# A change to a kernel

A Trainium2 kernel in Tile for eight cores. Each change is traced through the code before it is run; then its result is given, and at the end why.

## The inputs

From the reference program:

~~~python
D_MODEL = 2048
BATCH = 1
SEQ = 512
DEPTH = 1
DEC_BATCH = 1
DEC_SEQ = 256
PAST_LEN = 128
MIX_WIDTH = D_MODEL
F_WIDTH = MIX_WIDTH // 2
F_GROUPS = 8
F_CH = F_WIDTH // F_GROUPS
A_WIDTH = MIX_WIDTH - F_WIDTH
HEAD_DIM = 64
N_Q_HEADS = A_WIDTH // HEAD_DIM
N_KV_HEADS = 4
GQA_GROUP = N_Q_HEADS // N_KV_HEADS
KV_WIDTH = N_KV_HEADS * HEAD_DIM
IN_WIDTH = F_WIDTH + A_WIDTH + 2 * KV_WIDTH
WINDOW = 128
BLOCK = 128
ROPE_THETA = 10000.0
D_FF = 4 * D_MODEL
EPS = 1e-6
NEG_INF = -1e30
kernel_name = "hymba_fnet_swa_encoder"
_drawn_inputs = setup_float32
def setup_float32(seed: int = 0) -> dict:
    key = jax.random.key(0)
    ks = jax.random.split(key, 16)
    f32 = jnp.float32
    nrm = lambda k, shape, s: jax.random.normal(k, shape, f32) * s
    return {
        'x_prompt': nrm(ks[0], (BATCH, SEQ, D_MODEL), 1.0),
        'x_sample': nrm(ks[1], (DEC_BATCH, DEC_SEQ, D_MODEL), 1.0),
        'ln_mix_g': 1.0 + nrm(ks[2], (DEPTH, D_MODEL), 0.02),
        'w_in': nrm(ks[3], (DEPTH, D_MODEL, IN_WIDTH), D_MODEL ** -0.5),
        'w_fourier': nrm(ks[4], (DEPTH, F_GROUPS, F_CH, F_CH), F_CH ** -0.5),
        'attn_sink': nrm(ks[5], (DEPTH, N_Q_HEADS), 0.5),
        'out_norm_fourier_g': 1.0 + nrm(ks[6], (DEPTH, F_WIDTH), 0.02),
        'out_norm_attn_g': 1.0 + nrm(ks[7], (DEPTH, A_WIDTH), 0.02),
        'w_out': nrm(ks[8], (DEPTH, MIX_WIDTH, D_MODEL), MIX_WIDTH ** -0.5),
        'ln_mlp_g': 1.0 + nrm(ks[9], (DEPTH, D_MODEL), 0.02),
        'w_up': nrm(ks[10], (DEPTH, D_MODEL, D_FF), D_MODEL ** -0.5),
        'w_down': nrm(ks[11], (DEPTH, D_FF, D_MODEL), D_FF ** -0.5),
        'ln_final_g': 1.0 + nrm(ks[12], (D_MODEL,), 0.02),
    }
def setup_float32(seed=0):
    import zlib
    import numpy as np
    out = dict(_drawn_inputs(seed))
    spreads = {}
    factors = {'attn_sink': 8.0,
     'out_norm_fourier_g': 5.141,
     'out_norm_attn_g': 5.351,
     'ln_mlp_g': 3.671,
     'ln_final_g': 2.914}
    for name, (base, spread) in spreads.items():
        noise = np.random.default_rng([zlib.crc32(name.encode()), seed]).standard_normal(out[name].shape)
        drawn = base * np.exp(spread * noise) if base else spread * noise
        out[name] = __import__('jax').numpy.asarray(drawn.astype(out[name].dtype))
    for name, factor in factors.items():
        out[name] = (out[name] * factor).astype(out[name].dtype)
    return out
def setup_inputs():
    return {k: jnp.asarray(v).astype(jnp.bfloat16) for k, v in setup_float32(0).items()}
~~~

## The kernel

This version passes the check below. Parts that the changes do not touch are left out, as marked.

~~~python
import contextlib
import ml_dtypes
import numpy as np
import concourse.bass as bass
from concourse import mybir
BF = mybir.dt.bfloat16
F32 = mybir.dt.float32
ALU = mybir.AluOpType
ACT = mybir.ActivationFunctionType
AX = mybir.AxisListType
D = 2048
EPS = 1e-6
ALL8 = ("core_a", "core_b", "hbm")
def input_shard_spec():
    return {
        "w_up": (None, None, ALL8),
        "w_down": (None, ALL8, None),
        "w_out": (None, None, ALL8),
        "w_fourier": (None, ALL8, None, None),
        "attn_sink": (None, ALL8),
        "out_norm_fourier_g": (None, ALL8),
        "out_norm_attn_g": (None, ALL8),
        "ln_mlp_g": (None, ALL8),
    }
def _tables():
# ... lines 26 to 33 left out
    a = np.arange(512, dtype=np.float32)[None, :] * np.tile(inv, 4)[:, None].astype(np.float32)
    rope = np.stack([np.cos(a), np.sin(a)], axis=1)
# ... lines 36 to 42 left out
    kdup = np.zeros((128, 128), np.float32)
    kdup[:64, :64] = np.eye(64)
    kdup[:64, 64:] = np.eye(64)
    krot = np.zeros((128, 128), np.float32)
    krot[:64, :64] = r
    krot[:64, 64:] = r
    ident = np.eye(128)
# ... lines 50 to 52 left out
    small = np.concatenate([ident, rot, kdup, krot, mprev, mnext, cc.reshape(128, 256)], axis=1)
# ... lines 54 to 56 left out
class Plan:
    LAT = {"pe": 0.2, "dve": 0.2, "act": 0.2, "pool": 0.25, "dma": 1.5, "net": 1.0, "evt": 0.0}
    def __init__(self, pools):
        self.pools, self.tasks, self.writers, self.readers = pools, [], {}, {}
    def add(self, eng, dur, fn, r=(), w=(), al=None, pri=50):
        engs = eng if isinstance(eng, dict) else {eng: dur}
        i, deps = len(self.tasks), set()
        for key in r:
            deps.update(self.writers.get(key, ())[-1:])
        for key in w:
            deps.update(self.readers.get(key, ()))
            deps.update(self.writers.get(key, ())[-1:])
        for key in r:
            self.readers.setdefault(key, []).append(i)
        for key in w:
            self.writers.setdefault(key, []).append(i)
            if key not in r:
                self.readers[key] = [] if al is None else self.readers.get(key, [])
        self.tasks.append(dict(i=i, engs=engs, fn=fn, deps=deps, al=al, r=list(r), w=list(w), pri=pri))
# ... lines 76 to 133 left out
def kernel(tc, ins, outs):
    nc = tc.nc
    G = [list(range(8))]
    cs_np, rope_np, small_np, blk_np = _tables()
    cs_d = nc.inline_tensor(cs_np, name="t_cs")
    rope_d = nc.inline_tensor(rope_np, name="t_rope")
    small_d = nc.inline_tensor(small_np, name="t_small")
    blk_d = nc.inline_tensor(blk_np, name="t_blk")
    pid = nc.partition_id()
    SEQ = {
# ... lines 144 to 146 left out
    with contextlib.ExitStack() as es:
# ... lines 148 to 151 left out
        PS = {}
        def alloc(pool, key):
            if pool == "tp":
                PS[key] = pp[pool].tile([128, 8, 128], BF, name="ps_" + key, tag="tp")
            else:
                PS[key] = pp[pool].tile([128, 512], F32, name="ps_" + key, tag=pool)
        def ctile(shape, name, dt=BF):
            return cp.tile(shape, dt, name=name)
        def stile(shape, name, dt=F32):
            return st.tile(shape, dt, name=name)
        small = ctile([128, small_np.shape[1]], "small")
        ident, rot, kdup, krot, mprev, mnext = (small[:, i * 128 : (i + 1) * 128] for i in range(6))
# ... lines 164 to 166 left out
        wup = ctile([128, 16, 1024], "wup")
# ... lines 168 to 170 left out
        g_ownf = ctile([128, 4], "g_own", F32)
# ... lines 172 to 177 left out
        ones = ctile([128, 128], "ones")
        mhalf = ctile([128, 8], "mhalf", F32)
        uT = ctile([128, 8, 512], "uT")
# ... lines 181 to 186 left out
        dgm = ctile([128, 8, 128], "dgm")
# ... lines 188 to 192 left out
        junk2 = ctile([128, 256], "junk2")
# ... lines 194 to 203 left out
        win = wdn[:, 2:5, :].rearrange("p a n -> p (a n)").rearrange("p (c n) -> p c n", c=16)
        ropet, R1S, R1P = views(wdn, 5, 1024, 256, 512)
        rope = ropet.rearrange("p (a n) -> p a n", a=2)
# ... lines 207 to 212 left out
        B = dict(R1S=R1S, R1P=R1P, z0P=z0P, z1P=z1P, z2P=z2P, z0S=z0S, z1S=z1S, z2S=z2S, qS=qS, kS=kS, qP=qP, kP=kP, vS=vS, vP=vP, q1S=q1S, q1P=q1P,
                 abS=abS, abP=abP, ofS=ofS, oaS=oaS, ofP=ofP, oaP=oaP, t1P=t1P, t2P=t2P, t1S=t1S, t2S=t2S,
                 sq0P=sq0P, sq1P=sq1P, sq0S=sq0S, sq1S=sq1S)
        xown = wup[0:64, 14:16, :].rearrange("p c n -> p (c n)")
        sp = stile([128, 1], "sp")
        spg = stile([128, 8, 1], "spg")
        rown = stile([64, 8], "rown")
        for k, q in SEQ.items():
            N, nt = q["N"], q["nt"]
            q["W"] = 2 * N + 2 * nt
            q["xT"] = ctile([128, 16, N], "xT" + k)
            q["mix"] = ctile([128, q["W"]], "mix" + k)
            q["mg"] = ctile([128, 8, q["W"]], "mg" + k)
            q["x1g"] = ctile([128, 2, N], "x1g" + k)
            q["x1"] = ctile([128, 2, N], "x1" + k)
            q["hg"] = ctile([128, 8, 2, N], "hg" + k)
            q["x1n"] = ctile([128, nt, 256], "x1n" + k)
            q["x1f"] = ctile([128, nt, 256], "x1f" + k)
            q["r2"] = stile([128, nt], "r2" + k)
            q["ss"] = stile([128, nt], "ss" + k)
            q["ssh"] = stile([128, 2, nt], "ssh" + k)
            q["r1"] = stile([128, nt], "r1" + k)
            q["rm"] = stile([128, 2 * nt], "rm" + k)
            fx = q["hg"][:].rearrange("p r c n -> p (r c n)")
            fm = q["mg"][:].rearrange("p r n -> p (r n)")
            fu = wup[:].rearrange("p c n -> p (c n)")
            q["ga"] = [fx[:, i * D : (i + 1) * D] for i in range(nt)]
            q["rs"] = [fm[:, i * D : (i + 1) * D] for i in range(nt)]
            q["xo"] = xo = 0 if k == "S" else 2
            q["xt"] = [fu[:, (i + xo) * D : (i + xo + 1) * D] for i in range(nt)]
        shared = [spg[:]]
        for k, q in SEQ.items():
            shared += [q["mg"][:], q["hg"][:], q["x1f"][:]]
        cc_ctx = es.enter_context(tc.collective(replica_groups=G, shared_outs=shared, sems=21))
        sem_i = [0]
        def bcast(dst, src, **kw):
            sem = cc_ctx.sems[sem_i[0]]
            sem_i[0] += 1
            inc = cc_ctx.remote_dma_broadcast_einops(dst, src, remote_sem=sem, **kw)
            cc_ctx.wait_inc(sem, inc, acquire=[dst])
        nc.vector.memset(ones[:], 1.0)
        nc.vector.memset(mhalf[:], -0.5)
        nc.vector.memset(epsf[:], EPS)
        nc.vector.memset(sp[:], 0.0)
        for t in (qS, qP):
            nc.vector.memset(t[64:128, :], 0.0)
        for t in (q1S, q1P):
# ... lines 260 to 271 left out
        P = Plan(npool)
        add = P.add
        w_in = ins["w_in"]
        kv = pid // 2
        wsrc = w_in[0, :, :].rearrange("(c p) n -> p c n", p=128)
        SYNC = mybir.DependencyInfo(mybir.DependencyClass.Sync, mybir.DependencyReason.DATA)
        chainl = []
        def spaced(dma):
            chainl.append(dma)
            if len(chainl) > 2:
                tc.add_manual_dep(dma.ins, chainl[-3].ins.name, SYNC, reason="spaced loads")
        def copy(e, dst, src):
            (nc.vector.tensor_copy if e == "dve" else nc.scalar.copy)(dst, src)
        def mulc(e, dst, src, ap):
            if e == "dve":
                nc.vector.tensor_scalar(dst, src, ap, None, ALU.mult)
            else:
                nc.scalar.mul(dst, src, ap)
        def tt(dst, a, b, op=ALU.mult):
            nc.vector.tensor_tensor(dst, a, b, op)
        firstl = []
        def spaced3(dma):
            firstl.append(dma)
            if len(firstl) > 4:
                tc.add_manual_dep(dma.ins, firstl[-4].ins.name, SYNC, reason="spaced loads")
        def load(dur, dst, src, w, pri=0):
            add("dma", dur, lambda e: spaced3(nc.sync.dma_start(out=dst, in_=src)), w=w, pri=pri)
        def load_x(k, t):
            q = SEQ[k]
            load(1.58, q["xt"][t], q["x"][0, t * 128 : (t + 1) * 128, :], [f"wu{t + q['xo']}"])
        def load_win(lo, n, src0, name, dur):
            load(dur, win[:, :, lo : lo + n], wsrc[:, :, bass.ds(src0, n)], [f"{name}{c}" for c in range(4)])
        def load_own():
            load(0.8, xown, ins["x_prompt"][0, bass.ds(pid * 64, 64), :], ["wu7"])
        def load_kv():
            add("dma", 2.9, lambda e: (spaced3(nc.sync.dma_start(out=win[:, :, 256:320], in_=wsrc[:, :, bass.ds(kv * 64 + 2048, 64)])),
                                       spaced3(nc.sync.dma_start(out=win[:, :, 320:384], in_=wsrc[:, :, bass.ds(kv * 64 + 2304, 64)]))),
                w=[f"w2c{c}" for c in range(4)], pri=0)
            load(0.7, small[:, 128:], small_d[:, 128:], ["small"])
            load(0.75, rope, rope_d[:, :].rearrange("p (a n) -> p a n", a=2), ["rope"])
        def load_f():
            load_win(0, 128, pid * 128, "w0c", 2.9)
        load_x("S", 0)
        load_own()
        load_x("S", 1)
        load_win(128, 128, pid * 128 + 1024, "w1c", 2.9)
        load_x("P", 0)
        load_x("P", 1)
        load_kv()
        load_f()
        load_x("P", 2)
        load_x("P", 3)
        load(1.6, cs, cs_d[:, :].rearrange("p (a c n) -> p a c n", a=2, c=2), ["cs"])
        load(3.2, wout[:], ins["w_out"][0, :, :].rearrange("(c p) n -> p c n", p=128), ["wout"])
        add("dma", 0.2, lambda e: nc.sync.dma_start(out=blk[:], in_=blk_d[:, :]), w=["blk"], pri=1)
        def rstd(name, dst, dkey, src, skey, n, width, pri, np_=128):
            t = stile([np_, width], "t" + name)
            add("dve", 0.08, lambda e: nc.vector.tensor_scalar(t[:], src, 1.0 / n, EPS, ALU.mult, ALU.add), r=skey, w=["t" + name], pri=pri)
            add("pool", 0.4 + 0.15 * width, lambda e: nc.gpsimd.tensor_tensor(dst, t[:], mhalf[0:np_, 0:width], ALU.pow), r=["t" + name], w=[dkey], pri=pri)
        def trans_x(k, t, pri):
            q = SEQ[k]
            xt, xk = q["xt"][t], f"wu{t + q['xo']}"
            for h in range(2):
                key = f"tp{k}{t}{h}"
                def mm(e, h=h, key=key):
                    for c in range(8):
                        nc.tensor.transpose(PS[key][:, c, :], xt[:, (8 * h + c) * 128 : (8 * h + c + 1) * 128], ident)
                add("pe", 0.55, mm, r=[xk], w=[key], al=("tp", key), pri=pri)
                add({"dve": 0.6, "act": 0.9}, 0, lambda e, h=h, key=key: copy(e, q["xT"][:, 8 * h : 8 * h + 8, t * 128 : (t + 1) * 128], PS[key][:]), r=[key], w=[f"xT{k}{h}{t}"], pri=pri)
            junk = uT[:, 0:4, :].rearrange("p c n -> p (c n)")
            for h in range(2 if k == "S" else 0):
                sl = slice(1024 * h, 1024 * h + 1024)
                add("act", 1.05, lambda e, h=h, sl=sl: nc.scalar.activation(junk[:, sl], xt[:, sl], ACT.Square, accum_out=q["ssh"][:, h, t : t + 1]), r=[xk], w=[f"ssh{k}{t}{h}"], pri=pri + 2)
        def diag(dst, r, n):
            i_ = ident.rearrange("p (o n) -> p o n", o=1).to_broadcast([128, n, 128])
            r_ = r.rearrange("p (j o) -> p j o", o=1).to_broadcast([128, n, 128])
            tt(dst, i_, r_)
        def stat_x(k, pri, hf=0):
            q = SEQ[k]
            n = f"{k}{hf}"
            ts, cols = slice(2 * hf, 2 * hf + 2), slice(256 * hf, 256 * hf + 256)
            add("dve", 0.07, lambda e: tt(q["ss"][:, ts], q["ssh"][:, 0, ts], q["ssh"][:, 1, ts], ALU.add), r=[f"ssh{k}{t}{h}" for t in (2 * hf, 2 * hf + 1) for h in range(2)], w=["ss" + n], pri=pri)
            rstd("r1" + n, q["r1"][:, ts], "r1" + n, q["ss"][:, ts], ["ss" + n], D, 2, pri)
            add("dve", 0.34, lambda e: diag(dgm[:, 0:2, :], q["r1"][:, ts], 2), r=["r1" + n], w=["dgm"], pri=pri)
            key = "r" + n
            add("pe", 0.13, lambda e: nc.tensor.matmul(PS[key][:, 0:256], lhsT=ones[:], rhs=dgm[:, 0:2, :], start=True, stop=True), r=["dgm"], w=[key], al=("sm", key), pri=pri)
            add({"dve": 0.33, "act": 0.28}, 0, lambda e: copy(e, B["R1" + k][:, cols], PS[key][:, 0:256]), r=[key], w=["R1" + n], pri=pri)
        def stat_p(pri):
            junk = uT[0:64, 0:4, :].rearrange("p c n -> p (c n)")
            add("act", 1.9, lambda e: nc.scalar.activation(junk, xown, ACT.Square, accum_out=sp[0:64, :]), r=["wu7"], w=["sp"], pri=pri)
            add("net", 0.1, lambda e: bcast(spg[:], sp[:], repeat="R p n -> S p R n"), r=["sp"], w=["spg"], pri=-1)
            rstd("r1P", rown[:], "r1P", spg[0:64, :, 0], ["spg"], D, 8, pri, 64)
            dg = dgm[0:64, 0:4, :].rearrange("p a (b n) -> p (a b) n", b=2)
            def fd(e):
                i_ = ident[0:64, 0:64].rearrange("p (o n) -> p o n", o=1).to_broadcast([64, 8, 64])
                tt(dg, i_, rown[:].rearrange("p (j o) -> p j o", o=1).to_broadcast([64, 8, 64]))
            add("dve", 0.6, fd, r=["r1P"], w=["dgm"], pri=pri)
            add("pe", 0.27, lambda e: nc.tensor.matmul(PS["rP"][:], lhsT=ones[0:64, :], rhs=dgm[0:64, 0:4, :], start=True, stop=True), r=["dgm"], w=["rP"], al=("sm", "rP"), pri=pri)
            add({"dve": 0.6, "act": 0.5}, 0, lambda e: copy(e, R1P, PS["rP"][:]), r=["rP"], w=["R1P0", "R1P1"], pri=pri)
        def event(t, key):
            add("evt", t, lambda e: None, w=[key])
        def scale_win(m, pri, engs):
            for g in range(4):
                def f(e, g=g):
                    if e == "pool":
                        w = win[:, 4 * g : 4 * g + 4, m * 128 : (m + 1) * 128]
                        gb = gT[:, 4 * g : 4 * g + 4].rearrange("p (c o) -> p c o", o=1).to_broadcast([128, 4, 128])
                        nc.gpsimd.tensor_tensor(w, w, gb, ALU.mult)
                    else:
                        for c in range(4 * g, 4 * g + 4):
                            w = win[:, c, m * 128 : (m + 1) * 128]
                            mulc(e, w, w, gT[:, c : c + 1])
                add(engs, 0, f, r=["gT", f"w{m}c{g}"], w=[f"w{m}c{g}"], pri=pri)
        def channel_dft():
            for a in range(2):
                key = f"cw{a}"
                add("pe", 0.1, lambda e, a=a, key=key: nc.tensor.matmul(PS[key][:, 0:128], lhsT=cc[:, a * 128 : (a + 1) * 128], rhs=wf[:], start=True, stop=True), r=["start2", "small"], w=[key], al=("sm", key), pri=6)
                add("act", 0.16, lambda e, a=a, key=key: nc.scalar.mul(cw[:, a * 128 : (a + 1) * 128], PS[key][:, 0:128], 1.0 if a == 0 else -1.0), r=[key], w=["cw"], pri=6)
        def zproj(k, m, pri, hf=0):
            q = SEQ[k]
            key = f"z{m}{k}{hf}p"
            cols = slice(256 * hf, 256 * hf + 256)
            for g in range(4):
                def f(e, g=g):
                    for c in range(4 * g, 4 * g + 4):
                        nc.tensor.matmul(PS[key][:, 0:256], lhsT=win[:, c, m * 128 : (m + 1) * 128], rhs=q["xT"][:, c, cols], start=(c == 0), stop=(c == 15))
                add("pe", 0.525, f, r=[f"w{m}c{g}"] + [f"xT{k}{g // 2}{t}" for t in (2 * hf, 2 * hf + 1)], w=[key], al=("mm", key) if g == 0 else None, pri=pri)
            add("dve", 0.33, lambda e: tt(B[f"z{m}{k}"][:, cols], PS[key][:, 0:256], B["R1" + k][:, cols]), r=[key, f"R1{k}{hf}"], w=[f"z{m}{k}"], pri=pri)
        def sumsq(k, src, skey, slot, pri):
            q = SEQ[k]
            N, nt = q["N"], q["nt"]
            sq, key = B[f"sq{slot}{k}"], f"ss{slot}{k}"
            add("dve", 0.06 + 0.00055 * N, lambda e: tt(sq, src, src), r=[skey], w=[f"sq{slot}{k}"], pri=pri)
            def f(e):
                for t in range(nt):
                    nc.tensor.matmul(PS[key][:, t : t + 1], lhsT=sq[:, t * 128 : (t + 1) * 128], rhs=ones[:, 0:1], start=True, stop=True)
            add("pe", 0.03 * nt, f, r=[f"sq{slot}{k}"], w=[key], al=("sm", key), pri=pri)
            add("dve", 0.07, lambda e: nc.vector.tensor_copy(q["mix"][:, 2 * N + slot * nt : 2 * N + (slot + 1) * nt], PS[key][:, 0:nt]), r=[key], w=[f"mix{slot}s{k}"], pri=pri)
        def fourier(k, pri):
            q = SEQ[k]
            N, nt = q["N"], q["nt"]
            ab = B["ab" + k].rearrange("p (t n) -> p t n", t=nt)
            zf, zk = B["z0" + k], "z0" + k
            if k == "P":
                def fz(e):
                    tt(zuP[:, 0:256], zf[:, 0:256], zf[:, 256:512], ALU.add)
                    tt(zuP[:, 256:512], zf[:, 0:256], zf[:, 256:512], ALU.subtract)
                add("dve", 0.4, fz, r=["z0P"], w=["zuP"], pri=pri)
                zs, zk = zuP, "zuP"
            else:
                zs = zf
            for t in range(0, nt, 2):
                key = f"ab{k}{t}"
                def f(e, t=t, key=key):
                    for i in range(2):
                        nc.tensor.matmul(PS[key][:, i * 256 : (i + 1) * 256], lhsT=zs[:, (t + i) * 128 : (t + i + 1) * 128], rhs=cw[:], start=True, stop=True)
                add("pe", 0.26, f, r=[zk, "cw"], w=[key], al=("mm", key), pri=pri)
                add({"act": 0.48, "dve": 0.6}, 0, lambda e, t=t, key=key: copy(e, ab[:, t : t + 2, :].rearrange("p t n -> p (t n)"), PS[key][:]), r=[key], w=[f"ab{k}s{t}"], pri=pri)
            key = "of" + k + "p"
            for u in range(nt // 2):
                def f(e, u=u):
                    for t in range(2):
                        for a in range(2):
                            nc.tensor.matmul(PS[key][:, 256 * u : 256 * u + 256], lhsT=ab[:, 2 * u + t, a * 128 : (a + 1) * 128], rhs=cs[:, a, t, u : 512 : 2], start=(t == 0 and a == 0), stop=(a == 1 and t == 1))
                add("pe", 0.525, f, r=[f"ab{k}s{2 * u}", "cs"], w=[key], al=("mm", key) if u == 0 else None, pri=pri)
            of = B["of" + k]
            add("act", 0.08 + 0.0008 * N, lambda e: nc.scalar.mul(of.rearrange("p (n u) -> p n u", u=nt // 2), PS[key][:, 0:N].rearrange("p (u n) -> p n u", u=nt // 2), float(q["dft"])), r=[key], w=["of" + k], pri=pri)
            sumsq(k, of, "of" + k, 0, pri)
            add({"dve": 0.06 + 0.0004 * N, "act": 0.08 + 0.0008 * N}, 0, lambda e: mulc(e, q["mix"][:, 0:N], of, g_ownf[:, 0:1]), r=["of" + k, "g_own"], w=["mix0" + k], pri=pri)
        def ropes(k, pri):
            q = SEQ[k]
            N, nt = q["N"], q["nt"]
            t1, t2 = B["t1" + k], B["t2" + k]
            big, bf = 0.06 + 0.00106 * N, 0.06 + 0.00055 * N
            def combine(o, plain, pkey, rkey, big2):
                engs = {"dve": big2, "pool": 0.1 + 0.002 * N} if o == "q" else {"dve": big2}
                add(engs, 0, lambda e: (nc.gpsimd if e == "pool" else nc.vector).tensor_tensor(t2, plain(), rope[:, 0, 0:N], ALU.mult), r=[pkey, "rope"], w=["t2" + k], pri=pri)
                add("dve", big, lambda e: tt(t1, PS[rkey][:, 0:N], rope[:, 1, 0:N]), r=[rkey, "rope"], w=["t1" + k], pri=pri)
                if o == "k":
                    add("dve", bf, lambda e: tt(B["k" + k], t1, t2, ALU.add), r=["t1" + k, "t2" + k], w=["k" + k], pri=pri)
                else:
                    def fq(e):
                        tt(B["q" + k][0:64, :], t1[0:64, :], t2[0:64, :], ALU.add)
                        tt(B["q1" + k][64:128, :], t1[64:128, :], t2[64:128, :], ALU.add)
                    add("dve", 2 * bf, fq, r=["t1" + k, "t2" + k], w=["q" + k], pri=pri)
            zq, zkv = B["z1" + k], B["z2" + k]
            key = "rq" + k
            add("pe", 0.000513 * N, lambda e: nc.tensor.matmul(PS["rq" + k][:, 0:N], lhsT=rot, rhs=zq, start=True, stop=True), r=["z1" + k, "small"], w=[key], al=("sm", key), pri=pri)
            combine("q", lambda: zq, "z1" + k, key, bf)
            add("pe", 0.000513 * N, lambda e: nc.tensor.matmul(PS["rk" + k][:, 0:N], lhsT=kdup, rhs=zkv, start=True, stop=True), r=["z2" + k], w=["rk" + k], al=("sm", "rk" + k), pri=pri)
            add("pe", 0.000513 * N, lambda e: nc.tensor.matmul(PS["rl" + k][:, 0:N], lhsT=krot, rhs=zkv, start=True, stop=True), r=["z2" + k], w=["rl" + k], al=("sm", "rl" + k), pri=pri)
            combine("k", lambda: PS["rk" + k][:, 0:N], "rk" + k, "rl" + k, big)
            v = B["v" + k].rearrange("p (t a n) -> p t a n", t=nt, a=4)[:, :, 0:4:3, :]
            def f(e):
                for t in range(nt):
                    nc.tensor.transpose(PS["pv" + k][:, t, :], zkv[:, t * 128 : (t + 1) * 128], ident)
            add("pe", 0.06 * nt, f, r=["z2" + k], w=["pv" + k], al=("tp", "pv" + k), pri=pri)
            add({"act": 0.1 + 0.1 * nt, "dve": 0.1 + 0.12 * nt}, 0, lambda e: copy(e, v, PS["pv" + k][:, 0:nt, 64:128].rearrange("p t (o n) -> p t o n", o=1).to_broadcast([128, nt, 2, 64])), r=["pv" + k], w=["v" + k], pri=pri)
        def attention(k, pri):
# ... lines 471 to 473 left out
            for b in range(nt):
# ... lines 475 to 481 left out
                i = f"{k}{b}"
                def f(e, i=i, b=b, lo=lo, hi=hi, nk=nk):
                    for h in range(2):
                        key = f"s{i}{h}"
                        sc = PS[key]
                        nc.tensor.matmul(sc[:, 0:nk], lhsT=qr[h][:, b * 128 : (b + 1) * 128], rhs=kr[:, lo * 128 : (hi + 1) * 128], start=True, stop=False)
                        if lo < b:
                            nc.tensor.matmul(sc[:, 0:128], lhsT=ident, rhs=mprev, start=False, stop=(hi == b))
                        if hi > b:
                            nc.tensor.matmul(sc[:, nk - 128 : nk], lhsT=ident, rhs=mnext, start=False, stop=True)
# ... lines 492 to 495 left out
                def fn(e, mx=mx, negm=negm, es_=es_):
                    nc.vector.scalar_tensor_tensor(negm[:], mx[:], -0.125, nsink[:], ALU.mult, ALU.min)
                    tt(es_[:], negm[:], sinkf[:], ALU.add)
# ... lines 499 to 502 left out
                add("act", 0.1, lambda e, es_=es_: nc.scalar.activation(es_[:], es_[:], ACT.Exp), r=["es" + i], w=["es" + i], pri=pri)
                def fd(e, den=den, rec=rec, sums=sums, es_=es_):
                    tt(den[:], sums[:], es_[:], ALU.add)
                    nc.vector.reciprocal(rec[:], den[:])
                add("dve", 0.3, fd, r=["es" + i, f"sum{i}0", f"sum{i}1"], w=["rec" + i], pri=pri)
                def fp(e, pr=pr, rec=rec, nk=nk):
                    for h in range(2):
                        nc.vector.tensor_scalar(pr[:, h, 0:nk], pr[:, h, 0:nk], rec[:, h : h + 1], None, ALU.mult)
# ... lines 511 to 517 left out
                add({"act": 0.08 + 0.2 * nb, "dve": 0.06 + 0.14 * nb}, 0, lambda e, pt_sb=pt_sb, nb=nb, key=key: copy(e, pt_sb[:, 0 : 2 * nb, :], PS[key][:, 0 : 2 * nb, :]), r=[key], w=[ptk], pri=pri)
                def fv(e, pt_sb=pt_sb, nb=nb, lo=lo, b=b):
                    for h in range(2):
                        for j in range(nb):
# ... lines 522 to 527 left out
        def send_mix(k):
            q = SEQ[k]
            add("net", 0.0115 * q["N"], lambda e: bcast(q["mg"][:], q["mix"][:], repeat="R p n -> S p R n"), r=[f"mix0{k}", f"mix1{k}", f"mix0s{k}", f"mix1s{k}"], w=["mg" + k], pri=0)
        def outproj(k, pri):
# ... lines 532 to 540 left out
                add({"act": 0.08 + 0.0008 * N, "dve": 0.06 + 0.00105 * N}, 0, lambda e, a=a, key=key: copy(e, Rm[:, a, 0:N], PS[key][:, 0:N]), r=[key], w=[f"Rm{a}"], pri=pri)
            big = 0.06 + 0.00106 * N
            t = [w1[:, 0:N], w2f[:, 0:N]]
            for c in range(2):
                for a in range(2):
                    key = f"w{c}{a}{k}"
                    for g in range(2):
                        def f(e, a=a, g=g, key=key, c=c):
                            for rr in range(4 * g, 4 * g + 4):
                                nc.tensor.matmul(PS[key][:, 0:N], lhsT=wout[:, a * 8 + rr, c * 128 : (c + 1) * 128], rhs=mg[:, rr, a * N : (a + 1) * N], start=(rr == 0), stop=(rr == 7))
                        add("pe", 4 * 0.000513 * N, f, r=["mg" + k, "wout"], w=[key], al=(("op" if k == "P" and a else "mm"), key) if g == 0 else None, pri=pri)
                    add("dve", big, lambda e, a=a, key=key: tt(t[a], PS[key][:, 0:N], Rm[:, a, 0:N]), r=[key, f"Rm{a}"], w=[f"wt{a}"], pri=pri)
                    if a == 0:
                        add("dve", big, lambda e, c=c: tt(t[0], t[0], q["xT"][:, bass.ds(pid * 2 + c, 1), :].rearrange("p o n -> p (o n)"), ALU.add), r=["wt0"], w=["wt0"], pri=pri)
                add("dve", big, lambda e, c=c: tt(q["x1"][:, c, :], t[0], t[1], ALU.add), r=["wt0", "wt1"], w=[f"x1{k}{c}"], pri=pri)
                add({"dve": 0.06 + 0.0004 * N}, 0, lambda e, c=c: mulc(e, q["x1g"][:, c, :], q["x1"][:, c, :], g_ownf[:, 2 + c : 3 + c]), r=[f"x1{k}{c}"], w=[f"x1g{k}{c}"], pri=pri)
            add("net", 0.0115 * N, lambda e: bcast(q["hg"][:], q["x1g"][:], repeat="R p c n -> S p R c n"), r=[f"x1g{k}0", f"x1g{k}1"], w=["hg" + k], pri=0)
        def x1nat(k, pri):
            q = SEQ[k]
            nt = q["nt"]
            key = "n" + k
            def f(e):
                for t in range(nt):
                    for c in range(2):
                        nc.tensor.transpose(PS[key][:, 2 * t + c, :], q["x1"][:, c, t * 128 : (t + 1) * 128], ident)
            add("pe", 0.15 * nt, f, r=[f"x1{k}0", f"x1{k}1"], w=[key], al=("tp", key), pri=pri)
            add({"dve": 0.06 + 0.14 * nt, "act": 0.08 + 0.2 * nt}, 0, lambda e: copy(e, q["x1n"][:].rearrange("p t n -> p (t n)"), PS[key][:, 0 : 2 * nt, :].rearrange("p t n -> p (t n)")), r=[key], w=["x1n" + k], pri=pri)
            add("net", 0.2 * nt, lambda e: bcast(q["x1f"][:], q["x1n"][:], rearrange="R (S t) b n -> S (R t) b n", sizes=dict(S=8)), r=["x1n" + k, "hg" + k], w=["x1f" + k], pri=1)
            ss, t_ = stile([128, nt], "ss2" + k), stile([128, nt], "tr2" + k)
            def fs(e):
                for t in range(nt):
                    nc.scalar.activation(junk2[:], q["x1f"][:, t, :], ACT.Square, accum_out=ss[:, t : t + 1])
            add("act", 0.35 * nt, fs, r=["x1f" + k], w=["ss2" + k], pri=pri + 5)
            add("pe", 0.1, lambda e: nc.tensor.matmul(PS["r2" + k][:, 0:nt], lhsT=blk[:], rhs=ss[:], start=True, stop=True), r=["ss2" + k], w=["r2p" + k], al=("sm", "r2" + k), pri=pri)
            def fr(e):
                nc.vector.tensor_scalar(t_[:], PS["r2" + k][:, 0:nt], EPS, None, ALU.add)
                nc.vector.reciprocal(q["r2"][:], t_[:])
            add("dve", 0.3, fr, r=["r2p" + k, "r2" + k], w=["r2v" + k], pri=pri)
        def up(k, pri):
            q = SEQ[k]
            N = q["N"]
# ... lines 582 to 584 left out
                    def f(e, g=g, m=m, key=key):
                        for c in range(4 * g, 4 * g + 4):
                            nc.tensor.matmul(PS[key][:, 0:N], lhsT=wup[:, c, m * 128 : (m + 1) * 128], rhs=q["hg"][:, c // 2, c % 2, :], start=(c == 0), stop=(c == 15))
# ... lines 588 to 592 left out
        def down(k, b, pri, last=False):
# ... lines 594 to 598 left out
            def send(c0, c1):
                bcast(rs[16 * c0 : 16 * c1], pt[:, 256 * c0 : 256 * c1], rearrange="R (S t) (c n) -> S (c t) R n", sizes=dict(S=8, c=c1 - c0))
# ... lines 601 to 603 left out
                    def f(e, cg=cg, key=key, g=g):
                        for m in range(4 * g, 4 * g + 4):
                            nc.tensor.matmul(PS[key][:], lhsT=uT[:, m, b * 128 : (b + 1) * 128], rhs=wdn[:, m, cg * 512 : (cg + 1) * 512], start=(m == 0), stop=(m == 7))
# ... lines 607 to 620 left out
        def final(k, b, pri, last=False):
# ... lines 622 to 631 left out
                    def f(e, p0=p0, p1=p1):
                        for s_ in range(8):
                            nc.tensor.matmul(PS[key][p0:p1, 0:256], lhsT=ident[p0:p1, p0:p1], rhs=rs[p0:p1, s_, :], start=(s_ == 0), stop=(s_ == 7))
# ... lines 635 to 653 left out
        def spin(e):
            for _ in range(2):
                nc.tensor.matmul(PS["spin"][:, 0:128], lhsT=ones[:], rhs=ones[:], start=True, stop=True)
        for i in range(24):
            add("pe", 0.2, spin, w=["spin"], al=("op", "spin") if i == 0 else None, pri=99)
        trans_x("S", 0, 0)
        trans_x("S", 1, 0)
        event(5.0, "grow")
        event(9.5, "grow2")
        event(11.0, "start2")
# ... lines 664 to 666 left out
        def fg(e):
            nc.vector.tensor_copy(g_ownf[:], PS["g2"][:, 0, 0:4])
            nc.vector.tensor_copy(sinkf[:], sink[:])
            nc.vector.tensor_scalar(nsink[:], sinkf[:], -1.0, None, ALU.mult)
# ... lines 671 to 674 left out
        scale_win(2, 1, {"dve": 0.65, "act": 1.2, "pool": 0.95})
        zproj("S", 1, 2)
        zproj("S", 2, 2)
        stat_p(2)
        channel_dft()
        ropes("S", 3)
        for t in range(4):
            trans_x("P", t, 8)
        scale_win(0, 5, {"act": 1.2, "pool": 1.0})
        attention("S", 4)
        zproj("S", 0, 5)
        fourier("S", 5)
        send_mix("S")
        for i in (6, 7, 0, 1, 2, 3, 4, 5):
            add("dma", 1.58, lambda e, i=i: spaced(nc.sync.dma_start(out=wup[:, 2 * i : 2 * i + 2, :], in_=ins["w_up"][0, i * 256 : (i + 1) * 256, :].rearrange("(c p) n -> p c n", p=128))), w=[f"wu{i}"], pri=5)
        def lg(e):
            for c in range(8):
                sm = ins["ln_final_g"][c * 256 : (c + 1) * 256]
                nc.sync.dma_start(out=gfin[c * 16 : (c + 1) * 16, :], in_=sm.rearrange("(o n) -> o n", o=1).to_broadcast([16, 256]))
        for hf in range(2):
            zproj("P", 1, 9, hf)
            zproj("P", 2, 9, hf)
        ropes("P", 7)
        outproj("S", 5)
# ... lines 699 to 706 left out
        ABUF = [k2 for k2 in ("cs", "w0c0", "w0c1", "w0c2", "w0c3", "w1c0", "w1c1", "w1c2", "w1c3", "w2c0", "w2c1", "w2c2", "w2c3")]
# ... lines 708 to 725 left out
        E = mybir.EngineType
        es.enter_context(tc.manual_schedule(engines={E.PE, E.Activation, E.DVE, E.Pool, E.SP}))
        P.run(alloc)
~~~

## The check

Each version is built for the chip and then run in the instruction-level simulator with its race detector on. The run must end, and the outputs must be finite and agree with the reference within bounds. A version can fail by a data race, a semaphore race, a deadlock, NaN or inf, wrong values, a read of memory that it has not written, or a refusal by the build. The simulator fills memory that was never written with NaN and refuses most reads of bytes that still belong to an earlier tile. Tile gives a tile its slot at its first write; tiles of one tag take their slots in the order in which the code first writes them, while other ready work may be reordered; a deadlock over slots is found when the kernel is built.

## Change 1, to the kernel above

~~~diff
--- before.py
+++ after.py
@@ -13,6 +13,7 @@
 ALL8 = ("core_a", "core_b", "hbm")
 def input_shard_spec():
     return {
+        "x_prompt": (None, None, ALL8),
         "w_up": (None, None, ALL8),
         "w_down": (None, ALL8, None),
         "w_out": (None, None, ALL8),
@@ -213,24 +214,31 @@
         B = dict(R1S=R1S, R1P=R1P, z0P=z0P, z1P=z1P, z2P=z2P, z0S=z0S, z1S=z1S, z2S=z2S, qS=qS, kS=kS, qP=qP, kP=kP, vS=vS, vP=vP, q1S=q1S, q1P=q1P,
                  abS=abS, abP=abP, ofS=ofS, oaS=oaS, ofP=ofP, oaP=oaP, t1P=t1P, t2P=t2P, t1S=t1S, t2S=t2S,
                  sq0P=sq0P, sq1P=sq1P, sq0S=sq0S, sq1S=sq1S)
-        xown = wup[0:64, 14:16, :].rearrange("p c n -> p (c n)")
-        sp = stile([128, 1], "sp")
-        spg = stile([128, 8, 1], "spg")
-        rown = stile([64, 8], "rown")
         for k, q in SEQ.items():
             N, nt = q["N"], q["nt"]
             q["W"] = 2 * N + 2 * nt
-            q["xT"] = ctile([128, 16, N], "xT" + k)
             q["mix"] = ctile([128, q["W"]], "mix" + k)
             q["mg"] = ctile([128, 8, q["W"]], "mg" + k)
             q["x1g"] = ctile([128, 2, N], "x1g" + k)
-            q["x1"] = ctile([128, 2, N], "x1" + k)
+            if k == "P":
+                q["xs"] = ctile([128, 2, 514], "xs")
+                q["xT"] = [ctile([128, 8, 514], f"xT{hf}") for hf in range(2)]
+                q["xTc"] = lambda hf, c, xT=q["xT"]: xT[hf][:, c // 2, (c % 2) * 256 : (c % 2 + 1) * 256]
+                q["x1c"] = lambda c, xs=q["xs"]: xs[:, :, c * 256 : (c + 1) * 256]
+                q["x1t"] = lambda c, t, xs=q["xs"]: xs[:, t // 2, c * 256 + t % 2 * 128 : c * 256 + t % 2 * 128 + 128]
+            else:
+                q["xT"] = ctile([128, 16, N], "xT")
+                q["x1"] = ctile([128, 2, N], "x1")
+                q["xTc"] = lambda hf, c, xT=q["xT"]: xT[:, c, :]
+                q["x1c"] = lambda c, x1=q["x1"]: x1[:, c, :].rearrange("p (h n) -> p h n", h=1)
+                q["x1t"] = lambda c, t, x1=q["x1"]: x1[:, c, t * 128 : (t + 1) * 128]
             q["hg"] = ctile([128, 8, 2, N], "hg" + k)
             q["x1n"] = ctile([128, nt, 256], "x1n" + k)
             q["x1f"] = ctile([128, nt, 256], "x1f" + k)
             q["r2"] = stile([128, nt], "r2" + k)
             q["ss"] = stile([128, nt], "ss" + k)
             q["ssh"] = stile([128, 2, nt], "ssh" + k)
+            q["ssp"] = stile([128, nt], "ssp" + k)
             q["r1"] = stile([128, nt], "r1" + k)
             q["rm"] = stile([128, 2 * nt], "rm" + k)
             fx = q["hg"][:].rearrange("p r c n -> p (r c n)")
@@ -238,12 +246,12 @@
             fu = wup[:].rearrange("p c n -> p (c n)")
             q["ga"] = [fx[:, i * D : (i + 1) * D] for i in range(nt)]
             q["rs"] = [fm[:, i * D : (i + 1) * D] for i in range(nt)]
-            q["xo"] = xo = 0 if k == "S" else 2
-            q["xt"] = [fu[:, (i + xo) * D : (i + xo + 1) * D] for i in range(nt)]
-        shared = [spg[:]]
+            if k == "S":
+                q["xt"] = [fu[:, i * D : (i + 1) * D] for i in range(nt)]
+        shared = [t[:] for t in SEQ["P"]["xT"]]
         for k, q in SEQ.items():
             shared += [q["mg"][:], q["hg"][:], q["x1f"][:]]
-        cc_ctx = es.enter_context(tc.collective(replica_groups=G, shared_outs=shared, sems=21))
+        cc_ctx = es.enter_context(tc.collective(replica_groups=G, shared_outs=shared, sems=22))
         sem_i = [0]
         def bcast(dst, src, **kw):
             sem = cc_ctx.sems[sem_i[0]]
@@ -253,7 +261,6 @@
         nc.vector.memset(ones[:], 1.0)
         nc.vector.memset(mhalf[:], -0.5)
         nc.vector.memset(epsf[:], EPS)
-        nc.vector.memset(sp[:], 0.0)
         for t in (qS, qP):
             nc.vector.memset(t[64:128, :], 0.0)
         for t in (q1S, q1P):
@@ -296,31 +303,22 @@
                 tc.add_manual_dep(dma.ins, firstl[-4].ins.name, SYNC, reason="spaced loads")
         def load(dur, dst, src, w, pri=0):
             add("dma", dur, lambda e: spaced3(nc.sync.dma_start(out=dst, in_=src)), w=w, pri=pri)
-        def load_x(k, t):
-            q = SEQ[k]
-            load(1.58, q["xt"][t], q["x"][0, t * 128 : (t + 1) * 128, :], [f"wu{t + q['xo']}"])
-        def load_win(lo, n, src0, name, dur):
-            load(dur, win[:, :, lo : lo + n], wsrc[:, :, bass.ds(src0, n)], [f"{name}{c}" for c in range(4)])
-        def load_own():
-            load(0.8, xown, ins["x_prompt"][0, bass.ds(pid * 64, 64), :], ["wu7"])
+        def load_x(t):
+            load(1.58, SEQ["S"]["xt"][t], ins["x_sample"][0, t * 128 : (t + 1) * 128, :], [f"wu{t}"], -2)
+        def load_win(lo, n, src0, name, dur, pri=0):
+            load(dur, win[:, :, lo : lo + n], wsrc[:, :, bass.ds(src0, n)], [f"{name}{c}" for c in range(4)], pri)
         def load_kv():
             add("dma", 2.9, lambda e: (spaced3(nc.sync.dma_start(out=win[:, :, 256:320], in_=wsrc[:, :, bass.ds(kv * 64 + 2048, 64)])),
                                        spaced3(nc.sync.dma_start(out=win[:, :, 320:384], in_=wsrc[:, :, bass.ds(kv * 64 + 2304, 64)]))),
-                w=[f"w2c{c}" for c in range(4)], pri=0)
-            load(0.7, small[:, 128:], small_d[:, 128:], ["small"])
-            load(0.75, rope, rope_d[:, :].rearrange("p (a n) -> p a n", a=2), ["rope"])
-        def load_f():
-            load_win(0, 128, pid * 128, "w0c", 2.9)
-        load_x("S", 0)
-        load_own()
-        load_x("S", 1)
-        load_win(128, 128, pid * 128 + 1024, "w1c", 2.9)
-        load_x("P", 0)
-        load_x("P", 1)
+                w=[f"w2c{c}" for c in range(4)], pri=-2)
+        load_x(0)
+        load(0.76, SEQ["P"]["x1n"][:], ins["x_prompt"][0, :, :].rearrange("(t p) n -> p t n", p=128), ["xnP"], -2)
+        load_x(1)
+        load_win(128, 128, pid * 128 + 1024, "w1c", 2.9, -2)
         load_kv()
-        load_f()
-        load_x("P", 2)
-        load_x("P", 3)
+        load(0.7, small[:, 128:], small_d[:, 128:], ["small"])
+        load(0.75, rope, rope_d[:, :].rearrange("p (a n) -> p a n", a=2), ["rope"])
+        load_win(0, 128, pid * 128, "w0c", 2.9)
         load(1.6, cs, cs_d[:, :].rearrange("p (a c n) -> p a c n", a=2, c=2), ["cs"])
         load(3.2, wout[:], ins["w_out"][0, :, :].rearrange("(c p) n -> p c n", p=128), ["wout"])
         add("dma", 0.2, lambda e: nc.sync.dma_start(out=blk[:], in_=blk_d[:, :]), w=["blk"], pri=1)
@@ -328,20 +326,37 @@
             t = stile([np_, width], "t" + name)
             add("dve", 0.08, lambda e: nc.vector.tensor_scalar(t[:], src, 1.0 / n, EPS, ALU.mult, ALU.add), r=skey, w=["t" + name], pri=pri)
             add("pool", 0.4 + 0.15 * width, lambda e: nc.gpsimd.tensor_tensor(dst, t[:], mhalf[0:np_, 0:width], ALU.pow), r=["t" + name], w=[dkey], pri=pri)
-        def trans_x(k, t, pri):
-            q = SEQ[k]
-            xt, xk = q["xt"][t], f"wu{t + q['xo']}"
+        def trans_x(t, pri):
+            q = SEQ["S"]
+            xt, xk = q["xt"][t], f"wu{t}"
             for h in range(2):
-                key = f"tp{k}{t}{h}"
+                key = f"tpS{t}{h}"
                 def mm(e, h=h, key=key):
                     for c in range(8):
                         nc.tensor.transpose(PS[key][:, c, :], xt[:, (8 * h + c) * 128 : (8 * h + c + 1) * 128], ident)
-                add("pe", 0.55, mm, r=[xk], w=[key], al=("tp", key), pri=pri)
-                add({"dve": 0.6, "act": 0.9}, 0, lambda e, h=h, key=key: copy(e, q["xT"][:, 8 * h : 8 * h + 8, t * 128 : (t + 1) * 128], PS[key][:]), r=[key], w=[f"xT{k}{h}{t}"], pri=pri)
+                add("pe", 0.5, mm, r=[xk], w=[key], al=("tp", key), pri=pri)
+                add({"dve": 0.6, "act": 0.9}, 0, lambda e, h=h, key=key: copy(e, q["xT"][:, 8 * h : 8 * h + 8, t * 128 : (t + 1) * 128], PS[key][:]), r=[key], w=[f"xTS{h}{t}"], pri=pri)
             junk = uT[:, 0:4, :].rearrange("p c n -> p (c n)")
-            for h in range(2 if k == "S" else 0):
+            for h in range(2):
                 sl = slice(1024 * h, 1024 * h + 1024)
-                add("act", 1.05, lambda e, h=h, sl=sl: nc.scalar.activation(junk[:, sl], xt[:, sl], ACT.Square, accum_out=q["ssh"][:, h, t : t + 1]), r=[xk], w=[f"ssh{k}{t}{h}"], pri=pri + 2)
+                add("act", 1.05, lambda e, h=h, sl=sl: nc.scalar.activation(junk[:, sl], xt[:, sl], ACT.Square, accum_out=q["ssh"][:, h, t : t + 1]), r=[xk], w=[f"sshS{t}{h}"], pri=pri + 2)
+        def spread_x(pri):
+            q = SEQ["P"]
+            xn, xs = q["x1n"], q["xs"]
+            for hf in range(2):
+                key = f"tpP{hf}"
+                def mm(e, hf=hf, key=key):
+                    for c in range(2):
+                        for t in range(2):
+                            nc.tensor.transpose(PS[key][:, c * 2 + t, :], xn[:, 2 * hf + t, c * 128 : (c + 1) * 128], ident)
+                add("pe", 0.25, mm, r=["xnP"], w=[key], al=("tp", key), pri=pri)
+                add({"dve": 0.33, "act": 0.48}, 0, lambda e, hf=hf, key=key: copy(e, xs[:, hf, 0:512], PS[key][:, 0:4, :].rearrange("p t n -> p (t n)")), r=[key], w=[f"xsx{hf}"], pri=pri)
+                def sq(e, hf=hf):
+                    for t in (2 * hf, 2 * hf + 1):
+                        nc.scalar.activation(junk2[:], xn[:, t, :], ACT.Square, accum_out=q["ssp"][:, t : t + 1])
+                add("act", 0.8, sq, r=["xnP"], w=[f"ssp{hf}"], pri=pri)
+                add("dve", 0.07, lambda e, hf=hf: nc.vector.tensor_copy(xs[:, hf, 512:514], q["ssp"][:, 2 * hf : 2 * hf + 2]), r=[f"ssp{hf}"], w=[f"xss{hf}"], pri=pri)
+                add("net", 2.95, lambda e, hf=hf: bcast(q["xT"][hf][:], xs[:, hf, :], repeat="R p n -> S p R n"), r=[f"xsx{hf}", f"xss{hf}"], w=[f"xTP{hf}"], pri=-1)
         def diag(dst, r, n):
             i_ = ident.rearrange("p (o n) -> p o n", o=1).to_broadcast([128, n, 128])
             r_ = r.rearrange("p (j o) -> p j o", o=1).to_broadcast([128, n, 128])
@@ -350,24 +365,15 @@
             q = SEQ[k]
             n = f"{k}{hf}"
             ts, cols = slice(2 * hf, 2 * hf + 2), slice(256 * hf, 256 * hf + 256)
-            add("dve", 0.07, lambda e: tt(q["ss"][:, ts], q["ssh"][:, 0, ts], q["ssh"][:, 1, ts], ALU.add), r=[f"ssh{k}{t}{h}" for t in (2 * hf, 2 * hf + 1) for h in range(2)], w=["ss" + n], pri=pri)
+            if k == "P":
+                add("dve", 0.12, lambda e: nc.vector.tensor_reduce(q["ss"][:, ts], q["xT"][hf][:, :, 512:514].rearrange("p r j -> p j r"), AX.X, ALU.add), r=[f"xTP{hf}"], w=["ss" + n], pri=pri)
+            else:
+                add("dve", 0.07, lambda e: tt(q["ss"][:, ts], q["ssh"][:, 0, ts], q["ssh"][:, 1, ts], ALU.add), r=[f"ssh{k}{t}{h}" for t in (2 * hf, 2 * hf + 1) for h in range(2)], w=["ss" + n], pri=pri)
             rstd("r1" + n, q["r1"][:, ts], "r1" + n, q["ss"][:, ts], ["ss" + n], D, 2, pri)
             add("dve", 0.34, lambda e: diag(dgm[:, 0:2, :], q["r1"][:, ts], 2), r=["r1" + n], w=["dgm"], pri=pri)
             key = "r" + n
             add("pe", 0.13, lambda e: nc.tensor.matmul(PS[key][:, 0:256], lhsT=ones[:], rhs=dgm[:, 0:2, :], start=True, stop=True), r=["dgm"], w=[key], al=("sm", key), pri=pri)
             add({"dve": 0.33, "act": 0.28}, 0, lambda e: copy(e, B["R1" + k][:, cols], PS[key][:, 0:256]), r=[key], w=["R1" + n], pri=pri)
-        def stat_p(pri):
-            junk = uT[0:64, 0:4, :].rearrange("p c n -> p (c n)")
-            add("act", 1.9, lambda e: nc.scalar.activation(junk, xown, ACT.Square, accum_out=sp[0:64, :]), r=["wu7"], w=["sp"], pri=pri)
-            add("net", 0.1, lambda e: bcast(spg[:], sp[:], repeat="R p n -> S p R n"), r=["sp"], w=["spg"], pri=-1)
-            rstd("r1P", rown[:], "r1P", spg[0:64, :, 0], ["spg"], D, 8, pri, 64)
-            dg = dgm[0:64, 0:4, :].rearrange("p a (b n) -> p (a b) n", b=2)
-            def fd(e):
-                i_ = ident[0:64, 0:64].rearrange("p (o n) -> p o n", o=1).to_broadcast([64, 8, 64])
-                tt(dg, i_, rown[:].rearrange("p (j o) -> p j o", o=1).to_broadcast([64, 8, 64]))
-            add("dve", 0.6, fd, r=["r1P"], w=["dgm"], pri=pri)
-            add("pe", 0.27, lambda e: nc.tensor.matmul(PS["rP"][:], lhsT=ones[0:64, :], rhs=dgm[0:64, 0:4, :], start=True, stop=True), r=["dgm"], w=["rP"], al=("sm", "rP"), pri=pri)
-            add({"dve": 0.6, "act": 0.5}, 0, lambda e: copy(e, R1P, PS["rP"][:]), r=["rP"], w=["R1P0", "R1P1"], pri=pri)
         def event(t, key):
             add("evt", t, lambda e: None, w=[key])
         def scale_win(m, pri, engs):
@@ -394,8 +400,8 @@
             for g in range(4):
                 def f(e, g=g):
                     for c in range(4 * g, 4 * g + 4):
-                        nc.tensor.matmul(PS[key][:, 0:256], lhsT=win[:, c, m * 128 : (m + 1) * 128], rhs=q["xT"][:, c, cols], start=(c == 0), stop=(c == 15))
-                add("pe", 0.525, f, r=[f"w{m}c{g}"] + [f"xT{k}{g // 2}{t}" for t in (2 * hf, 2 * hf + 1)], w=[key], al=("mm", key) if g == 0 else None, pri=pri)
+                        nc.tensor.matmul(PS[key][:, 0:256], lhsT=win[:, c, m * 128 : (m + 1) * 128], rhs=q["xTc"](hf, c), start=(c == 0), stop=(c == 15))
+                add("pe", 0.525, f, r=[f"w{m}c{g}"] + ([f"xTP{hf}"] if k == "P" else [f"xTS{g // 2}{t}" for t in range(2)]), w=[key], al=("mm", key) if g == 0 else None, pri=pri)
             add("dve", 0.33, lambda e: tt(B[f"z{m}{k}"][:, cols], PS[key][:, 0:256], B["R1" + k][:, cols]), r=[key, f"R1{k}{hf}"], w=[f"z{m}{k}"], pri=pri)
         def sumsq(k, src, skey, slot, pri):
             q = SEQ[k]
@@ -458,8 +464,8 @@
             key = "rq" + k
             add("pe", 0.000513 * N, lambda e: nc.tensor.matmul(PS["rq" + k][:, 0:N], lhsT=rot, rhs=zq, start=True, stop=True), r=["z1" + k, "small"], w=[key], al=("sm", key), pri=pri)
             combine("q", lambda: zq, "z1" + k, key, bf)
-            add("pe", 0.000513 * N, lambda e: nc.tensor.matmul(PS["rk" + k][:, 0:N], lhsT=kdup, rhs=zkv, start=True, stop=True), r=["z2" + k], w=["rk" + k], al=("sm", "rk" + k), pri=pri)
-            add("pe", 0.000513 * N, lambda e: nc.tensor.matmul(PS["rl" + k][:, 0:N], lhsT=krot, rhs=zkv, start=True, stop=True), r=["z2" + k], w=["rl" + k], al=("sm", "rl" + k), pri=pri)
+            add("pe", 0.000513 * N, lambda e: nc.tensor.matmul(PS["rk" + k][:, 0:N], lhsT=kdup, rhs=zkv, start=True, stop=True), r=["z2" + k, "rq" + k], w=["rk" + k], al=("sm", "rk" + k), pri=pri)
+            add("pe", 0.000513 * N, lambda e: nc.tensor.matmul(PS["rl" + k][:, 0:N], lhsT=krot, rhs=zkv, start=True, stop=True), r=["z2" + k, "rk" + k], w=["rl" + k], al=("sm", "rl" + k), pri=pri)
             combine("k", lambda: PS["rk" + k][:, 0:N], "rk" + k, "rl" + k, big)
             v = B["v" + k].rearrange("p (t a n) -> p t a n", t=nt, a=4)[:, :, 0:4:3, :]
             def f(e):
@@ -541,6 +547,7 @@
                 add({"act": 0.08 + 0.0008 * N, "dve": 0.06 + 0.00105 * N}, 0, lambda e, a=a, key=key: copy(e, Rm[:, a, 0:N], PS[key][:, 0:N]), r=[key], w=[f"Rm{a}"], pri=pri)
             big = 0.06 + 0.00106 * N
             t = [w1[:, 0:N], w2f[:, 0:N]]
+            hv = lambda ap: ap.rearrange("p (h n) -> p h n", n=256)
             for c in range(2):
                 for a in range(2):
                     key = f"w{c}{a}{k}"
@@ -551,9 +558,12 @@
                         add("pe", 4 * 0.000513 * N, f, r=["mg" + k, "wout"], w=[key], al=(("op" if k == "P" and a else "mm"), key) if g == 0 else None, pri=pri)
                     add("dve", big, lambda e, a=a, key=key: tt(t[a], PS[key][:, 0:N], Rm[:, a, 0:N]), r=[key, f"Rm{a}"], w=[f"wt{a}"], pri=pri)
                     if a == 0:
-                        add("dve", big, lambda e, c=c: tt(t[0], t[0], q["xT"][:, bass.ds(pid * 2 + c, 1), :].rearrange("p o n -> p (o n)"), ALU.add), r=["wt0"], w=["wt0"], pri=pri)
-                add("dve", big, lambda e, c=c: tt(q["x1"][:, c, :], t[0], t[1], ALU.add), r=["wt0", "wt1"], w=[f"x1{k}{c}"], pri=pri)
-                add({"dve": 0.06 + 0.0004 * N}, 0, lambda e, c=c: mulc(e, q["x1g"][:, c, :], q["x1"][:, c, :], g_ownf[:, 2 + c : 3 + c]), r=[f"x1{k}{c}"], w=[f"x1g{k}{c}"], pri=pri)
+                        if k == "P":
+                            add("dve", big, lambda e, c=c: tt(hv(t[0]), hv(t[0]), q["x1c"](c), ALU.add), r=["wt0", "xsx1"], w=["wt0"], pri=pri)
+                        else:
+                            add("dve", big, lambda e, c=c: tt(t[0], t[0], q["xT"][:, bass.ds(pid * 2 + c, 1), :].rearrange("p o n -> p (o n)"), ALU.add), r=["wt0"], w=["wt0"], pri=pri)
+                add("dve", big, lambda e, c=c: tt(q["x1c"](c), hv(t[0]), hv(t[1]), ALU.add), r=["wt0", "wt1"], w=[f"x1{k}{c}"], pri=pri)
+                add({"dve": 0.06 + 0.0004 * N}, 0, lambda e, c=c: mulc(e, hv(q["x1g"][:, c, :]), q["x1c"](c), g_ownf[:, 2 + c : 3 + c]), r=[f"x1{k}{c}"], w=[f"x1g{k}{c}"], pri=pri)
             add("net", 0.0115 * N, lambda e: bcast(q["hg"][:], q["x1g"][:], repeat="R p c n -> S p R c n"), r=[f"x1g{k}0", f"x1g{k}1"], w=["hg" + k], pri=0)
         def x1nat(k, pri):
             q = SEQ[k]
@@ -562,9 +572,9 @@
             def f(e):
                 for t in range(nt):
                     for c in range(2):
-                        nc.tensor.transpose(PS[key][:, 2 * t + c, :], q["x1"][:, c, t * 128 : (t + 1) * 128], ident)
+                        nc.tensor.transpose(PS[key][:, 2 * t + c, :], q["x1t"](c, t), ident)
             add("pe", 0.15 * nt, f, r=[f"x1{k}0", f"x1{k}1"], w=[key], al=("tp", key), pri=pri)
-            add({"dve": 0.06 + 0.14 * nt, "act": 0.08 + 0.2 * nt}, 0, lambda e: copy(e, q["x1n"][:].rearrange("p t n -> p (t n)"), PS[key][:, 0 : 2 * nt, :].rearrange("p t n -> p (t n)")), r=[key], w=["x1n" + k], pri=pri)
+            add({"dve": 0.06 + 0.14 * nt, "act": 0.08 + 0.2 * nt}, 0, lambda e: copy(e, q["x1n"][:].rearrange("p t n -> p (t n)"), PS[key][:, 0 : 2 * nt, :].rearrange("p t n -> p (t n)")), r=[key], w=["x1n" + k, "xn" + k], pri=pri)
             add("net", 0.2 * nt, lambda e: bcast(q["x1f"][:], q["x1n"][:], rearrange="R (S t) b n -> S (R t) b n", sizes=dict(S=8)), r=["x1n" + k, "hg" + k], w=["x1f" + k], pri=1)
             ss, t_ = stile([128, nt], "ss2" + k), stile([128, nt], "tr2" + k)
             def fs(e):
@@ -656,8 +666,9 @@
                 nc.tensor.matmul(PS["spin"][:, 0:128], lhsT=ones[:], rhs=ones[:], start=True, stop=True)
         for i in range(24):
             add("pe", 0.2, spin, w=["spin"], al=("op", "spin") if i == 0 else None, pri=99)
-        trans_x("S", 0, 0)
-        trans_x("S", 1, 0)
+        trans_x(0, 0)
+        trans_x(1, 0)
+        spread_x(0)
         event(5.0, "grow")
         event(9.5, "grow2")
         event(11.0, "start2")
@@ -675,23 +686,21 @@
         scale_win(2, 1, {"dve": 0.65, "act": 1.2, "pool": 0.95})
         zproj("S", 1, 2)
         zproj("S", 2, 2)
-        stat_p(2)
         channel_dft()
         ropes("S", 3)
-        for t in range(4):
-            trans_x("P", t, 8)
         scale_win(0, 5, {"act": 1.2, "pool": 1.0})
         attention("S", 4)
         zproj("S", 0, 5)
         fourier("S", 5)
         send_mix("S")
-        for i in (6, 7, 0, 1, 2, 3, 4, 5):
+        for i in (2, 3, 4, 5, 6, 7, 0, 1):
             add("dma", 1.58, lambda e, i=i: spaced(nc.sync.dma_start(out=wup[:, 2 * i : 2 * i + 2, :], in_=ins["w_up"][0, i * 256 : (i + 1) * 256, :].rearrange("(c p) n -> p c n", p=128))), w=[f"wu{i}"], pri=5)
         def lg(e):
             for c in range(8):
                 sm = ins["ln_final_g"][c * 256 : (c + 1) * 256]
                 nc.sync.dma_start(out=gfin[c * 16 : (c + 1) * 16, :], in_=sm.rearrange("(o n) -> o n", o=1).to_broadcast([16, 256]))
         for hf in range(2):
+            stat_x("P", 8, hf)
             zproj("P", 1, 9, hf)
             zproj("P", 2, 9, hf)
         ropes("P", 7)
~~~

### Trace

1. The hunks in order.
   - The spec shards `x_prompt` on its last dim.
   - `xown`, `sp`, `spg` and `rown` go.
   - Prompt tiles become `xs` [128,2,514] and two `xT{hf}` [128,8,514], with accessors `xTc`, `x1c` and `x1t`; `x1P` goes and `ssp` is new.
   - `q["xt"]` is kept for S only.
   - `shared` holds the two xT tiles in place of `spg`; sems go 21 to 22.
   - The prompt load goes into `x1n`; some of the other loads get new priorities.
   - `trans_x` serves S only; `spread_x` is new (tag tp, two broadcasts).
   - `stat_x` gains a P branch and `stat_p` goes.
   - `zproj` uses `xTc`.
   - `ropes` adds reads of `rq` and `rk`.
   - `outproj` and `x1nat` use the accessors; `x1nat` also writes key `xnP`.
   - The w_up order changes; `stat_x("P", 8, hf)` is called before each half's zproj.

2. Does the load fit the shard? `ins["x_prompt"][0, :, :]` is now 512 x 256 (2048/8). With `"(t p) n -> p t n"`, p=128, it is [128,4,256]. `x1nP` is [128,nt,256] with nt=4. Shapes agree, each row run is 512 B, and the key is `xnP`.

3. `spread_x` by hand.
   - hf=0: c=0,t=0 goes to slot 0 from `xn[:, 0, 0:128]`; c=0,t=1 to slot 1; c=1,t=0 to slot 2; c=1,t=1 to slot 3.
   - hf=1 reads tiles 2 and 3.
   - The copy flattens four slots into `xs[:, hf, 0:512]`, so channel chunk c of token tile t sits at c\*256 + (t%2)\*128. `x1t` computes exactly that, with `t // 2` as half.
   - The tp tile is [128,8,128] BF, one 2 KiB bank. A 2-byte transpose writes unit-step even runs of 128, which is the case where the Trainium skill's PSUM page says each element lands at its own address.
   - The copy reads PSUM and writes SBUF from ACT or DVE, which is legal.

4. Does the wire layout match the contraction? The source is `xs[:, hf, :]`, 514 columns, and the destination is [128,8,514] with `"R p n -> S p R n"`, the pattern already used for `mg`. Rank r owns features 256r to 256r+255, so global chunk c is rank c//2, half c%2. `xTc(hf, c)` is `xT[hf][:, c // 2, (c % 2) * 256 : ...]`: c=0 is rank 0 column 0; c=7 is rank 3 column 256; c=15 is rank 7 column 256. This agrees with `pid * 2 + c` on the S path. The row offset is 1028 bytes, a whole number of elements.

5. The statistics. `sq` fills `ssp[:, t]` for both tiles of a half; `tensor_copy` casts two fp32 values to bf16 at `xs[:, hf, 512:514]`. Could bf16 spoil the sum? Each of eight partials carries at most about 0.4% error, halved by the power -0.5 and averaged over ranks; that is near the rounding of the bf16 `dgm` diagonal. The reduce reads [128,2,8] (step 514) and writes fp32 `ss`, so no low-precision output. `1.0 / n` with D gives the mean over all 2048 features. The same-engine pair sharing `junk2` is ACT to ACT, tracked by Tile.

6. New names: who writes first? `xTP{hf}` is written by the broadcast, which reads `xsx{hf}` and `xss{hf}`; all 514 columns are filled before sending. `R1P0` and `R1P1` come from `"R1" + n`; zproj reads `R1{k}{hf}`. `rP0` and `rP1` allocate from sm under names not otherwise printed. `ssp` of S and `ssh` of P are never written or read; a slot is given only at a first write, so they take none.

7. x1 is written over `xs`. Could that beat the send? In plan order, x1P needs `wt0`, hence `mgP`, hence the mix, hence z of both halves. The half 1 z task depends on the half 0 writer of the same key through `self.writers.get(key, ())[-1:]`, hence on both `xTP0` and `xTP1`, whose tasks emit the broadcasts. So the overwrite is traced after both sends. Completion of the local read is then a write-after-read on tile `xs`, which Tile tracks by access history. The own-column read `x1c(c)` precedes the write on the `wt0`, `wt1` chain, and c=0 and c=1 touch disjoint columns. The 512:514 statistics are not overwritten.

8. `x1n` reuse. `x1nat` writes `["x1nP", "xnP"]`, so it depends on the four readers of `xnP` (two transposes, two squares). For S, `xnS` has no other user. Closed by that key.

9. Shapes in outproj. `hv` splits N into (h,256): P is [128,2,256], S [128,1,256]. `x1c` of S has h=1, of P [128,2,256]. DVE operands are SBUF, three dims, all on 128 partitions. The list `t` is the one already used by `t[a]`.

10. Semaphores. One broadcast is removed (`spg`) and two are added; 21 - 1 + 2 = 22. `sem_i` hands each broadcast its own semaphore, so no shared count. Both xT tiles are in `shared`, and neither has a local writer; their readers declare `xTP{hf}`, so they are traced after the wait.

11. Rope reads. rk's matmul now counts as a reader of `rq`; rl's as a reader of `rk`. If slots are freed after all readers, rk needs a second sm slot while `rq` is held. At least two slots likely exist. Could rqS and rqP both be held and starve rk? `run` and the pool sizes are left out, so this stays open; P's rope follows a broadcast, zproj and lower priorities (7 against 3), so the overlap is unlikely.

12. w_up order. `wu2` to `wu7` no longer hold prompt data, so those loads have no predecessor; `wu0` and `wu1` come last, after trans_x S readers via the same keys. `spaced` depends only on earlier loads.

13. Space. xT grows 64 B, `xs` (2056 B) replaces `x1P` (2048 B), and the small tiles about cancel. Growth is near 100 B per partition; the total cannot be formed.

14. Leftover users of `q["x1"]`, `q["xt"]` or `spg` for P could sit in the omitted parts of down, final and attention; no printed line uses them.

15. Weighing: no printed line leads to a failure. The riskiest new access is the in-place x1 write into `xs`, closed by the `wt0` dependency and Tile's tracking of the send's read. The residual risk is slot planning in unseen `run` and a stale name in omitted lines. The forecast is that the version passes.

Verdict before the run: it passes the check (chance of passing: 75 in 100).

### Result

The version passed the check.

## Why change 1 passed

A near version read memory that it had not written, or went out of bounds:

~~~text
concourse.bass_interp.WorkerFailure: Worker process crashed during simulation: 1 (exit code 1), 2 (exit code 1), 5 (exit code 1), 6 (exit code 1), 7 (exit code 1), 8 (exit code 1)
Worker 1 raised RuntimeError: Attempt to read data for sbuf tensor small_119 (id: 6) accessed memory that's uninitialized
(The other workers' errors are in this exception's `raised`, and on stderr.)
~~~

From that version to this one:

~~~diff
--- before.py
+++ after.py
@@ -466,5 +466,5 @@
             combine("q", lambda: zq, "z1" + k, key, bf)
             add("pe", 0.000513 * N, lambda e: nc.tensor.matmul(PS["rk" + k][:, 0:N], lhsT=kdup, rhs=zkv, start=True, stop=True), r=["z2" + k, "rq" + k], w=["rk" + k], al=("sm", "rk" + k), pri=pri)
-            add("pe", 0.000513 * N, lambda e: nc.tensor.matmul(PS["rl" + k][:, 0:N], lhsT=krot, rhs=zkv, start=True, stop=True), r=["z2" + k], w=["rl" + k], al=("sm", "rl" + k), pri=pri)
+            add("pe", 0.000513 * N, lambda e: nc.tensor.matmul(PS["rl" + k][:, 0:N], lhsT=krot, rhs=zkv, start=True, stop=True), r=["z2" + k, "rk" + k], w=["rl" + k], al=("sm", "rl" + k), pri=pri)
             combine("k", lambda: PS["rk" + k][:, 0:N], "rk" + k, "rl" + k, big)
             v = B["v" + k].rearrange("p (t a n) -> p t a n", t=nt, a=4)[:, :, 0:4:3, :]
~~~

The riskiest place is the `krot` operand. `krot` is a slice of `small`, and columns 128 onward are filled by `load(0.7, small[:, 128:], small_d[:, 128:], ["small"])`. In the printed lines a task's dependencies come only from its declared keys (`deps` in `add`). In `ropes` only the `rq` matmul declares `"small"`. The `rk` matmul reads `kdup` and the `rl` matmul reads `krot`, and neither names it.

In the near version `rk` followed `rq` through its key, but `rl` declared only `z2`. Nothing stopped the planner from emitting it before the load. Tile orders a read after writes already traced, so such a read finds unwritten bytes. The message says exactly that: `small_119` "accessed memory that's uninitialized". It does not name the instruction; the only differing line is the `rl` task, which reads `krot`, so the missing order was that matmul's.

Adding `"rk" + k` makes the chain `small`, `rq`, `rk`, `rl`, so `krot` is written first on every schedule. The rule comes from the code and the message.

The kernel before the change has neither key. There, likely, the load stood directly after the `w2c` loads at the same `pri=0`, well ahead of `z2`. Change 1 moved the `x` and `win` loads that feed `z1` and `z2` to -2 and left `small` at 0. `run` is left out, so that part is likely only.

On a chip. No chip run of this version is shown, and a pass in the simulator leaves that open.

The trace in hindsight. The outcome was right, but the deciding risk was missed. Step 11 read the new `rq` and `rk` keys only as slot holding ("starve rk"); their work is to order `kdup` and `krot` after the load of `small`, which no step checked. Step 15's "riskiest new access is the in-place x1 write" is false: the near run failed on `small`. Step 12's "`wu2` to `wu7` no longer hold prompt data" is false for `wu6`: prompt tiles lay in `wu2` to `wu5` and `xown` in `wu7`.

Steps 11 and 14 rested on left-out lines; the pass settles both doubts for the simulator: no slot deadlock, no stale name that failed. Steps 3, 4, 7 and 10 recount correctly.

To carry over. When a change moves load priorities in a plan ordered by declared keys, check that every task reading a slice of a loaded table names that load's key or depends on a task that does.
